# A change to a kernel

A Trainium2 kernel in raw Bass. Each change is traced through the code before it is run; then its result is given, and at the end why.

## The inputs

From the reference program:

~~~python
D_MODEL = 2048
BATCH = 1
SEQ = 256
DEPTH = 1
D_CONV = D_MODEL // 2
CONV_GROUPS = 16
CONV_WIDTH = 3
D_ATTN = D_MODEL - D_CONV
N_HEADS = 8
HEAD_DIM = D_ATTN // N_HEADS
D_MIX = D_CONV + D_ATTN
D_IN = 4 * D_CONV + 4 * D_ATTN
MOBA_BLOCK = 256
MOBA_TOPK = 3
Q_CHUNK = 64
EPS = 1e-6
CONV_WIDTH_2 = D_MODEL // 2
CONV_KERNEL = 31
SSM_WIDTH = D_MODEL // 2
SSM_GROUP = 16
SSM_GROUPS = SSM_WIDTH // SSM_GROUP
SSM_STATE = 64
N_BRANCHES = 2
IN_WIDTH = 2 * CONV_WIDTH_2 + SSM_WIDTH + N_BRANCHES * D_MODEL
PEER_HEADS = 8
PEER_KEYS = 128
PEER_EXPERTS = PEER_KEYS * PEER_KEYS
PEER_QDIM = 256
PEER_HALF = PEER_QDIM // 2
PEER_TOPK = 16
PEER_TOKEN_BLOCK = 128
RMS_EPS = 1e-6
LN_EPS = 1e-5
DT_MIN = 1e-3
DT_MAX = 1e-1
_drawn_inputs = setup_inputs
def setup_inputs(seed=0):
    out = dict(first_inputs(seed))
    for name, value in second_inputs(seed + 1).items():
        if name != "x":
            out[name + "_2"] = value
    return out
def setup_inputs(seed=0):
    import zlib
    import numpy as np
    out = dict(_drawn_inputs(seed))
    spreads = {}
    factors = {'norm_mix_2': 3.772,
     'b_gate_2': 26.162,
     'conv_b_dw_2': 13.373,
     'conv_ln_g_2': 13.105,
     'conv_ln_b_2': 24.348,
     'ssm_a_re_2': 64.0,
     'ssm_a_im_2': 19.653,
     'ssm_log_dt_2': 20.602,
     'ssm_b_re_2': 31.662,
     'ssm_b_im_2': 31.44,
     'ssm_c_re_2': 32.6,
     'ssm_c_im_2': 30.749,
     'norm_final_2': 20.167,
     'norm_ffn_2': 13.841}
    for name, (base, spread) in spreads.items():
        noise = np.random.default_rng([zlib.crc32(name.encode()), seed]).standard_normal(out[name].shape)
        drawn = base * np.exp(spread * noise) if base else spread * noise
        out[name] = __import__('jax').numpy.asarray(drawn.astype(out[name].dtype))
    for name, factor in factors.items():
        out[name] = (out[name] * factor).astype(out[name].dtype)
    return out
~~~

## The kernel

This version passes the check below. Parts that the changes do not touch are left out, as marked.

~~~python
from contextlib import ExitStack, contextmanager
import concourse.bass as bass
import concourse.mybir as mybir
F32 = mybir.dt.float32
F32R = mybir.dt.float32r
I32 = mybir.dt.int32
U32 = mybir.dt.uint32
ALU = mybir.AluOpType
ACT = mybir.ActivationFunctionType
AX_X = mybir.AxisListType.X
P = 128
T = 256
TT = T // P
D = 2048
KD = D // P
HALF = D // 2
KH = HALF // P
HEADS = 8
HEAD_DIM = P
EPS = 1e-6
LN_EPS = 1e-5
GROUPS, STATE, GCH = 64, 64, 16
PAIRS = GROUPS // 2
HPAIRS = PAIRS // 2
CHUNK = 16
# ... lines 26 to 34 stand in the diff
PSLOTS = 2
SQ = 4
TILE_IN = 0
TILE_OUT = TILE_IN + 64
# ... lines 39 to 42 left out
TILE_WQ = TILE_OUT2 + 16
TILES = TILE_WQ + 16
# ... lines 45 to 61 left out
class Chain:
# ... lines 63 to 73 left out
    def loop(self, start, end, steps):
        before = self.n
        with self.eng.Fori(start, end) as i:
            self.base, self.n = i * steps + (before - start * steps), 0
            yield i
            assert self.n == steps, (self.n, steps)
        self.base, self.n = 0, before + (end - start) * steps
def build(nc, d):
    ctx = ExitStack()
    with ctx:
        def sb(name, shape, dt=F32):
            return ctx.enter_context(nc.sbuf_tensor(name, shape, dt))
        def sem(name):
# ... lines 87 to 97 stand in the diff
        norm_ws = sb("norm_ws", [P, 2048])
        ident = sb("ident", [P, P])
        ones = sb("ones", [P, P])
        params = sb("params", [P, 512])
        lam_f = sb("lam_f", [P, 4, PAIRS])
        powers = sb("powers", [P, 2, CHUNK, PAIRS])
        small = sb("small", [P, 64])
        ps = ctx.enter_context(nc.psum_tensor("ps", [P, 8, 512], F32))
        slots_f = slots[:, :, :].rearrange("p a b -> p (a b)")
        x_f = x_t[:, :, :].rearrange("p a b -> p (a b)")
        op_a, op_b = opnd[:, 0], opnd[:, 1]
        def slot(s, n=1):
            if isinstance(s, int):
                return slots_f[:, s * T:(s + n) * T]
            return slots_f[:, bass.ds(s * T, n * T)]
# ... lines 113 to 115 left out
        eps_c, ln_eps_c = small[:, 0:1], small[:, 1:2]
        att_nmax, att_max, att_sum, att_rsum = small[:, 2:4], small[:, 4:6], small[:, 6:8], small[:, 8:10]
        out_ss, out_sd, out_rs = small[:, 10:12], small[:, 12:14], small[:, 14:16]
# ... lines 119 to 131 left out
        h_tok = work[:, 0:4096].rearrange("p (a b) -> p a b", a=TT)
        y_tok = work[:, 4096:8192].rearrange("p (a b) -> p a b", a=TT)
        vec = slots_f[:, 60 * T:62 * T].rearrange("p (a b) -> p a b", a=4)
        bt = slots_f[:, 56 * T:64 * T].rearrange("p (c a b) -> p c a b", c=2, a=KH)
        ct = slots_f[:, 48 * T:56 * T].rearrange("p (c a b) -> p c a b", c=2, a=KH)
        subk = slots_f[:, SUBK0 * T:(SUBK0 + 8) * T].rearrange("p (a b) -> p a b", a=16)
        subt = slots_f[:, SUBT0 * T:(SUBT0 + 8) * T].rearrange("p (a b) -> p a b", a=16)
        key_s = x_f.rearrange("p (t a b) -> p t a b", t=TT, a=16)
        diag = x_f[:, 0:2048].rearrange("p (a b) -> p a b", a=16)
        gain_b = x_f[:, 2048:4096]
        tk = slots_f[:, TOPK0 * T:64 * T]
# ... lines 143 to 145 left out
        tk_pos, tk_hi, tk_lo = (tk[:, 1152 + 128 * n:1280 + 128 * n].bitcast(U32) for n in range(3))
        tk_hif, tk_lof, tk_e1, tk_e2 = (tk[:, 1536 + 128 * n:1664 + 128 * n] for n in range(4))
        picks = tk[:, 2048:2304].bitcast(U32)
        gates, dots, pick_w = tk[:, 2304:2560], tk[:, 2560:2816], tk[:, 2816:3072]
# ... lines 150 to 160 stand in the diff
        ps_v = ps[:, 0:4, :]
        x_in = [sem(f"x_in{t}") for t in range(TT)]
        raw_landed = [sem(f"raw_landed{b}") for b in range(NSLAB)]
        vec_in, ssm_in, b_in, c_in, subk_in, gain_in = (sem(n) for n in ("vec_in", "ssm_in", "b_in", "c_in", "subk_in", "gain_in"))
# ... lines 165 to 167 left out
        proj_done, proj_freed = sem("proj_done"), sem("proj_freed")
        w_high_ready, w_low_ready = sem("w_high_ready"), sem("w_low_ready")
        o_high_ready, o_low_ready = sem("o_high_ready"), sem("o_low_ready")
        misc_done, misc_freed = sem("misc_done"), sem("misc_freed")
# ... lines 172 to 184 left out
        picks_ready, best_ready, best_exp, dots_ready, gelu_ready, w_ready, diag_ready = (
            sem(n) for n in ("picks_ready", "best_ready", "best_exp", "dots_ready", "gelu_ready", "w_ready", "diag_ready"))
        zero_ready = sem("zero_ready")
        gathered = [sem(f"gathered{n}") for n in range(ROWS)]
        row_free = [sem(f"row_free{n}") for n in range(ROWS)]
        v_summed, v_read, y_ready, out_squared, out_rooted, normed, stored = (
            sem(n) for n in ("v_summed", "v_read", "y_ready", "out_squared", "out_rooted", "normed", "stored"))
        def freed(n):
            return n + PSLOTS
        M_X = 0
        M_VEC = M_X + 8
        M_LAM = M_VEC + 1
        M_BC = M_LAM + 1
# ... lines 198 to 205 stand in the diff
            for t in range(TT):
                sp.dma_start(x_tok0[:, t, :], d["x"][0, t * P:(t + 1) * P, :]).then_inc(x_in[t], 16)
            def matrix(name):
                return d[name][0].rearrange("(k p) n -> p k n", p=P)
            w_in, w_out, w_in2, w_val, w_gate, w_cv, w_out2, w_q = (matrix(n) for n in (
                "w_in", "w_out", "w_in_2", "ssm_w_val_2", "ssm_w_gate_2", "conv_w_out_2", "w_out_2", "peer_w_q_2"))
            def load(w, col, last_tile):
                at = len(slab_ends)
                if at >= NSLAB:
                    sp.wait_ge(proj_done, slab_ends[at - NSLAB])
                n = SLAB // w.shape[1]
                sp.dma_start(w_raw[:, at % NSLAB, :].rearrange("p (k n) -> p k n", n=n),
                             w[:, :, col:col + n]).then_inc(raw_landed[at % NSLAB], 16)
                slab_ends.append(last_tile)
# ... lines 220 to 243 left out
            sp.wait_ge(picks_ready, len(HEAD_PARTS) + 1)
            sp.dma_start(gain_b, d["norm_final_2"].partition_broadcast(P)).then_inc(gain_in, 16)
            for t in range(TT):
                for half in range(2):
                    cols = slice(half * HALF, (half + 1) * HALF)
                    sp.wait_ge(normed, 2 * t + half + 1)
                    sp.dma_start(d["out"][0, t * P:(t + 1) * P, cols], y_tok[:, t, cols]).then_inc(stored, 16)
            sp.wait_ge(stored, 16 * 2 * TT)
        @block.gpsimd
        def _(pool):
            nc.gpsimd.memset(ident[:, :], 0.0).then_inc(consts_set, 1)
            nc.gpsimd.memset(ones[:, :], 1.0).then_inc(consts_ready, 1)
            pool.wait_ge(consts_set, 1)
            nc.gpsimd.affine_select(out=ident[:, :], in_=ident[:, :], compare_op=ALU.not_equal, fill=1.0, base=0,
                                    pattern=[[-1, P]], channel_multiplier=1).then_inc(consts_ready, 1)
            nc.gpsimd.memset(c_diag, 0.0).then_inc(cdiag_cleared, 1)
            for k in range(KD):
                pool.wait_ge(o_high_ready, k + 1)
                nc.gpsimd.tensor_tensor(o_low[:, k, :], op_a[:, k, :], o_high[:, k, :], ALU.subtract).then_inc(o_low_ready, 1)
            pool.wait_ge(misc_done, M_X + 8)
# ... lines 264 to 266 left out
                nc.gpsimd.affine_select(out=mask[:, lo:lo + P], in_=mask[:, lo:lo + P], compare_op=ALU.is_ge,
                                        fill=-3.0e38, base=0, pattern=[[-1, P]],
                                        channel_multiplier=1).then_inc(mask_ready, 1)
            pool.wait_ge(merged, KD)
# ... lines 271 to 295 stand in the diff
            def tile(tile0, t, operand, order=None, ready=None):
                kts = operand.shape[1]
                per = SLAB // kts // P
                n = t % per
                if n == 0:
                    pe.wait_ge(raw_landed[len(slabs) % NSLAB], 16 * (len(slabs) // NSLAB + 1))
                    slabs.append(tile0 + t)
                w = w_raw[:, (len(slabs) - 1) % NSLAB, :].rearrange("p (k n) -> p k n", k=kts)[:, :, n * P:(n + 1) * P]
                pe.wait_ge(proj_freed, tile0 + t + 1)
                order = list(range(kts)) if order is None else order
                for k in order:
                    if ready is not None:
                        pe.wait_ge(*ready(k))
                    mm = nc.tensor.matmul(ps_p[:, t % PSLOTS, :], w[:, k, :], operand[:, k, :], start=(k == order[0]),
                                          stop=(k == order[-1]))
                mm.then_inc(proj_done, 1)
            def split_product(i, order=None, ready=None):
                t = split_tile(i)
                slabs.append(t)
                at = split_slab(i) % NSLAB
                high = w_high[:, i % NHIGH, :].rearrange("p (k n) -> p k n", k=KD)
# ... lines 317 to 327 left out
                for k in order:
                    mm = nc.tensor.matmul(out, low[:, k, :], o_high[:, k, :], start=False, stop=(k == order[-1]))
                mm.then_inc(proj_done, 1)
            def misc_bank(m, first):
                pe.wait_ge(misc_freed, m if first else m - 1)
                return ps_m[:, m % 2, :]
            def sum_square(n, count, q0, r):
# ... lines 335 to 337 left out
                nc.tensor.matmul(ps_n[:, 0:T], ones[:, :], sq[:, n % SQ, :], start=(n == 0),
                                 stop=(n == count - 1), skip_group_check=True).then_inc(sq_summed, 1)
# ... lines 340 to 344 left out
            for g in range(4):
                for t in range(TT):
# ... lines 347 to 349 left out
                    bank = misc_bank(m, m == 0) if m >= 2 else ps_m[:, m % 2, :]
                    for j in range(4):
                        k = 4 * g + j
                        tr = nc.tensor.transpose(bank[:, j * P:(j + 1) * P], x_tok0[:, t, k * P:(k + 1) * P], ident[:, :])
                    tr.then_inc(misc_done, 1)
            pe.wait_ge(vec_in, 16 * 14)
            bank = misc_bank(M_VEC, True)
            for j, n in enumerate((90, 64, 124, 124)):
                tr = nc.tensor.transpose(bank[:, j * P:j * P + n], vec[0:n, j, :], ident[0:n, 0:n])
            tr.then_inc(misc_done, 1)
            for n in range(KD):
                sum_square(n, KD, 0, 1)
            for t in range(24):
                split_product(SPLIT_IN + t, ready=(lambda k: k + 1) if t == 0 else None)
                if t == LAM_AFTER:
                    pe.wait_ge(ssm_coef, 1)
                    bank = misc_bank(M_LAM, True)
                    for j in range(4):
                        tr = nc.tensor.transpose(bank[:, j * P:j * P + PAIRS],
                                                 slot(56 + j // 2)[0:PAIRS, (j % 2) * P:(j % 2 + 1) * P], ident[0:PAIRS, 0:PAIRS])
                    tr.then_inc(misc_done, 1)
            for head in range(HEADS):
# ... lines 372 to 378 left out
                for j in range(2):
                    tr = nc.tensor.transpose(ps_o[:, j * P:(j + 1) * P], att_v[:, j * P:(j + 1) * P], ident[:, :])
                tr.then_inc(v_turned, 1)
# ... lines 382 to 387 left out
                for j in range(3):
                    tr = nc.tensor.transpose(ps_pt[:, j * P:(j + 1) * P], att_p[:, j * P:(j + 1) * P], ident[:, :])
                tr.then_inc(probs_turned, 1)
# ... lines 391 to 403 left out
            for t in range(16):
# ... lines 405 to 411 left out
                for u in range(2 * (t - 4), 2 * (t - 3)) if 4 <= t < 8 else ():
                    bank = misc_bank(M_BC + u, u == 0)
                    c, half = (u // 2) % 2, u % 2
                    for j in range(4):
                        a = 4 * half + j
                        src = b_diag[:, c, 4 * a:4 * a + 4, :].rearrange("p r h -> p (r h)") if u < 4 else c_diag[:, c, a, :]
                        tr = nc.tensor.transpose(bank[:, j * P:(j + 1) * P], src, ident[:, :])
                    tr.then_inc(misc_done, 1)
# ... lines 420 to 423 left out
            def ssm_inputs(half):
                pe.wait_ge(proj_freed, freed(TILE_IN2 + 8))
                for n in range(HPAIRS):
                    pr = HPAIRS * half + n
                    a, j = pr // 4, pr % 4
                    bank = misc_bank(M_BU[half] + n, n == 0)
                    for c in range(2):
                        mm = nc.tensor.matmul(bank[:, c * T:(c + 1) * T], bt[32 * j:32 * j + 32, c, a, :],
                                              slot(SSM0 + a)[32 * j:32 * j + 32, :], start=True, stop=True)
                    mm.then_inc(misc_done, 1)
            def ssm_outputs(half):
                pe.wait_ge(scanned, half + 1)
                for n in range(4):
                    a = 4 * half + n
                    bank = misc_bank(M_CY[half] + n, n == 0)
                    for j in range(4):
                        for c in range(2):
                            mm = nc.tensor.matmul(bank[32 * j:32 * j + 32, 0:T], ct[:, c, a, 32 * j:32 * j + 32],
                                                  xs[:, c, 4 * n + j, :], start=(c == 0), stop=(c == 1))
                    mm.then_inc(misc_done, 1)
            pe.wait_ge(misc_freed, M_BC + 8)
# ... lines 445 to 454 left out
            for t in range(32):
                tile(TILE_VG, t, op_b[:, 0:KH, :], ready=(lambda k: (z_ready, k + 1)) if t == 0 else None)
                if t == LN_MEAN:
                    pe.wait_ge(conv_done, 1)
                    pe.wait_ge(rooted, 12)
                    for n in range(KH):
                        mm = nc.tensor.matmul(ps_n[:, 0:T], ones[:, :], slot(CONV0 + n), start=(n == 0), stop=(n == KH - 1))
                    mm.then_inc(centred, 1)
# ... lines 463 to 466 left out
            for t in range(16):
                tile(TILE_CV, t, op_b[:, KH:KD, :], ready=(lambda k: (conv_act, k + 1)) if t == 0 else None)
            for t in range(16):
                split_product(SPLIT_OUT2 + t, ready=(lambda k: 2 * KD + k + 1) if t == 0 else None)
                if 11 <= t < 15:
# ... lines 472 to 474 left out
                    bank = misc_bank(M_SUB + u, u == 0)
                    for j in range(4):
                        tr = nc.tensor.transpose(bank[:, j * P:(j + 1) * P], subk[:, 4 * u + j, :], ident[:, :])
                    tr.then_inc(misc_done, 1)
# ... lines 479 to 516 stand in the diff
                mm.then_inc(v_summed, 1)
        @block.scalar
        def _(act):
            def act_copy(dst, src):
                return nc.scalar.activation(dst, src, ACT.Copy)
            def row(j, r, src, n):
                act.dma_start(vec[r:r + n, j, :], src).then_inc(vec_in, 16)
# ... lines 524 to 544 left out
            def split_high(i):
                s = split_slab(i)
                act.wait_ge(raw_landed[s % NSLAB], 16 * (s // NSLAB + 1))
                if i >= NHIGH:
                    act.wait_ge(proj_done, split_tile(i - NHIGH) + 1)
                act_copy(w_high[:, i % NHIGH, :], w_raw[:, s % NSLAB, :]).then_inc(w_high_ready, 1)
            def square(n, q0, src):
                if q0 + n >= SQ:
                    act.wait_ge(sq_summed, q0 if n < SQ else q0 + n - SQ + 1)
                nc.scalar.activation(sq[:, n % SQ, :], src, ACT.Square).then_inc(squared, 1)
            def root(r, q_end, width, eps=eps_c, summed=sq_summed):
# ... lines 556 to 558 left out
                nc.scalar.activation(sdev[:, 0:T], ps_n[:, 0:T], ACT.Sqrt, bias=eps, scale=1.0 / width).then_inc(rooted, 1)
            def read_out(tile0, n, dst, func=ACT.Copy, **kw):
                act.wait_ge(proj_done, tile0 + (n + 1))
                return nc.scalar.activation(dst, ps_p[:, n % PSLOTS, :], func, **kw).then_inc(proj_freed, 1)
            for n in range(KD):
                act.wait_ge(misc_freed, M_X + TT * (n // 4 + 1))
# ... lines 565 to 569 left out
            for k in range(KD):
                act.wait_ge(h_scaled, k + 1)
                act_copy(o_high[:, k, :], op_a[:, k, :]).then_inc(o_high_ready, 1)
            act.wait_ge(cdiag_cleared, 1)
            for c, name in enumerate(("ssm_c_re_2", "ssm_c_im_2")):
                src = d[name][0].rearrange("(a g) h p -> g h a p", g=8)
                for g in range(8):
                    act.dma_start(c_diag[GCH * g:GCH * g + GCH, c, :, STATE * (g % 2):STATE * (g % 2) + STATE],
                                  src[g]).then_inc(c_in, 16)
            act.wait_ge(misc_done, M_X + 8)
# ... lines 580 to 585 left out
            def head_inputs(head):
# ... lines 587 to 589 left out
                act_copy(att_v, slot(head + V0)).then_inc(v_copied, 1)
            def one_head(head):
                act.wait_ge(head_summed, head + 1)
                act.wait_ge(rstd_ready, head + 1)
                nc.scalar.activation(sdev, ps_n, ACT.Sqrt, bias=eps_c, scale=1.0 / HEAD_DIM).then_inc(rooted, 1)
# ... lines 595 to 599 left out
                for j, (lo, hi) in enumerate(((0, P), (P, 3 * P))):
                    act.wait_ge(nmax_ready, head + 1)
                    nc.scalar.activation(att_p[:, lo:hi], att_s[:, lo:hi], ACT.Exp, bias=att_nmax[:, j:j + 1],
                                         scale=HEAD_DIM ** -0.5, accum_out=att_sum[:, j:j + 1]).then_inc(exp_ready, 1)
# ... lines 604 to 606 left out
                act_copy(att_pt, ps_pt).then_inc(pt_ready, 1)
# ... lines 608 to 613 left out
                act_copy(slot(head + Q0), ps_o).then_inc(out_ready, 1)
# ... lines 615 to 635 left out
            act.wait_ge(proj_done, TILE_OUT)
            for k in range(KD):
# ... lines 638 to 641 left out
                src, dst = (Q0 + k, KH + k) if k < KH else (HC0 + k - KH, k - KH)
                act_copy(o_high[:, dst, :], slot(src)).then_inc(o_high_ready, 1)
            def out_squares(tile0, split0, q0, first, per, first_bank, bank_out):
                for n in range(KD):
# ... lines 646 to 651 left out
                    for u in range(per * (n - first), per * (n - first + 1)) if first <= n < first + 4 else ():
                        act.wait_ge(misc_done, first_bank + u + 1)
                        dst, scale = bank_out(u)
                        nc.scalar.activation(dst, ps_m[:, (first_bank + u) % 2, :], ACT.Copy, scale=scale).then_inc(misc_freed, 1)
            def ssm_matrix(u):
                c, half = (u // 2) % 2, u % 2
                dst = (bt if u < 4 else ct)[:, c, 4 * half:4 * half + 4, :].rearrange("p a b -> p (a b)")
# ... lines 659 to 663 left out
            def ssm_inputs(half):
                for n in range(HPAIRS):
                    m = M_BU[half] + n
                    act.wait_ge(misc_done, m + 1)
                    act_copy(xs[:, :, n, :], ps_m[:, m % 2, :].rearrange("p (c t) -> p c t", c=2)).then_inc(misc_freed, 1)
# ... lines 669 to 687 left out
            for n in range(32):
# ... lines 689 to 694 left out
                if n == LN_MEAN:
                    act.wait_ge(centred, 1)
                    act.wait_ge(rstd_ready, 12)
                    nc.scalar.activation(sdev[:, 0:T], ps_n[:, 0:T], ACT.Copy, scale=1.0 / HALF).then_inc(rooted, 1)
# ... lines 699 to 702 left out
                elif n == LN_VAR:
                    root(14, 56, HALF, ln_eps_c)
                elif n == LN_OUT:
                    for k in range(KH):
                        act.wait_ge(ln_scaled, k + 1)
                        nc.scalar.activation(op_b[:, KH + k, :], slot(CONV0 + k), ACT.Silu,
                                             bias=params[:, C_LNB + k:C_LNB + k + 1]).then_inc(conv_act, 1)
            act.wait_ge(proj_done, TILE_CV)
            for k in range(KD):
                if k == KH:
                    for n in range(2):
                        split_high(SPLIT_OUT2 + n)
                    act.wait_ge(proj_done, TILE_OUT2)
                act.wait_ge(merged, k + 1)
                act_copy(o_high[:, k, :], op_a[:, k, :]).then_inc(o_high_ready, 1)
            def keys_out(u):
                return subt[:, 4 * u:4 * u + 4, :].rearrange("p a b -> p (a b)"), 1.0
# ... lines 720 to 735 stand in the diff
                act.wait_ge(best_ready, t + 1)
                nc.scalar.activation(gates[:, t * P:(t + 1) * P], gates[:, t * P:(t + 1) * P], ACT.Exp).then_inc(best_exp, 1)
            softmax_exp(0)
            for t in range(TT):
# ... lines 740 to 751 stand in the diff
                act.wait_ge(y_ready, t + 1)
                nc.scalar.activation(onehot, y_tok[:, t, :], ACT.Square, accum_out=out_ss[:, t:t + 1]).then_inc(out_squared, 1)
                act.wait_ge(out_squared, t + 1)
                nc.scalar.activation(out_sd[:, t:t + 1], out_ss[:, t:t + 1], ACT.Sqrt, bias=eps_c, scale=1.0 / D).then_inc(out_rooted, 1)
        @block.vector
        def _(dve):
            own = Chain(dve, dve_step)
            v = nc.vector
            v.memset(eps_c, EPS).then_inc(eps_ready, 1)
            v.memset(ln_eps_c, LN_EPS).then_inc(eps_ready, 1)
            v.memset(ps_p, 0.0).then_inc(proj_freed, PSLOTS)
            v.memset(ps_o, 0.0).then_inc(out_ready, 1)
            for g in range(4):
                for t in range(TT):
                    m = M_X + TT * g + t
                    dve.wait_ge(misc_done, m + 1)
                    v.tensor_copy(x_t[:, 4 * g:4 * g + 4, t * P:(t + 1) * P],
                                  ps_m[:, m % 2, :].rearrange("p (a b) -> p a b", a=4)).then_inc(misc_freed, 1)
            dve.wait_ge(misc_done, M_VEC + 1)
            bank = ps_m[:, M_VEC % 2, :]
            own.step(v.tensor_copy(params[:, 0:90], bank[:, 0:90]))
            own.step(v.tensor_copy(params[:, 128:192], bank[:, 128:192]))
            own.step(v.tensor_copy(params[:, C_TAP:C_TAP + 124], bank[:, 256:380]))
            v.tensor_copy(params[:, C_TAP + 124:C_TAP + 248], bank[:, 384:508]).then_inc(misc_freed, 1)
            dve.wait_ge(misc_freed, M_VEC + 1)
            def split_low(i):
                s = split_slab(i)
                dve.wait_ge(w_high_ready, i + 1)
                v.tensor_tensor(w_low[:, s % NSLAB, :], w_raw[:, s % NSLAB, :], w_high[:, i % NHIGH, :], ALU.subtract).then_inc(w_low_ready, 1)
# ... lines 781 to 892 left out
            dve.wait_ge(misc_done, M_LAM + 1)
            v.tensor_copy(lam_f[:, :, :], ps_m[:, M_LAM % 2, :].rearrange("p (a b) -> p a b", a=4)[:, :, 0:PAIRS]).then_inc(misc_freed, 1)
            dve.wait_ge(misc_freed, M_LAM + 1)
            pw = att_qk[:, 0:256], att_qk[:, 256:512]
            dve.wait_ge(misc_done, M_X + 8)
# ... lines 898 to 926 left out
            v.tensor_copy(small[:, 40:41], small[:, 0:1]).then_inc(bdiag_ready, 1)
# ... lines 928 to 997 left out
            for k in range(KD):
                src, dst = (Q0 + k, KH + k) if k < KH else (HC0 + k - KH, k - KH)
                dve.wait_ge(o_high_ready, KD + k + 1)
                v.tensor_tensor(o_low[:, dst, :], slot(src), o_high[:, dst, :], ALU.subtract).then_inc(o_low_ready, 1)
            split_low(SPLIT_OUT + 1)
            def add_residual(tile0, split0, q0):
                for n in range(KD + 2):
                    if n < KD:
                        dve.wait_ge(proj_done, tile0 + n + 1)
                        v.tensor_tensor(x_t[:, n, :], x_t[:, n, :], ps_p[:, n % PSLOTS, :], ALU.add).then_inc(proj_freed, 1)
# ... lines 1008 to 1036 left out
            def scan(half):
                dve.wait_ge(misc_freed, M_BU[half] + 16)
# ... lines 1039 to 1056 left out
                with own.loop(1, CHUNKS, 5) as k:
                    before = xs_cj[:, :, bass.ds(k - 1, 1), CHUNK - 1:CHUNK].rearrange("p (c r) k j -> p c r (k j)", c=2)
# ... lines 1059 to 1070 left out
                v.tensor_copy(small[:, 41 + half:42 + half], small[:, 0:1]).then_inc(scanned, 1)
            def skip_sum(half):
                for n in range(4):
                    a, m = 4 * half + n, M_CY[half] + n
                    dve.wait_ge(misc_done, m + 1)
                    own.do(v.scalar_tensor_tensor(out=slot(SSM0 + a), in0=slot(SSM0 + a), scalar=params[:, C_SKIP + a:C_SKIP + a + 1],
                                                  in1=ps_m[:, m % 2, 0:T], op0=ALU.mult, op1=ALU.add))
                    v.tensor_copy(small[:, 44:45], small[:, 0:1]).then_inc(ssm_sum, 1)
                    v.tensor_copy(small[:, 45:46], small[:, 0:1]).then_inc(misc_freed, 1)
# ... lines 1080 to 1083 left out
            dve.wait_ge(misc_done, M_CY[1] + 4)
# ... lines 1085 to 1087 left out
            v.tensor_copy(small[:, 51:52], small[:, 0:1]).then_inc(glu_ready, 1)
            for n in range(KH):
                last = TAPS2 - 1
# ... lines 1091 to 1112 left out
            v.tensor_copy(small[:, 43:44], small[:, 0:1]).then_inc(conv_done, 1)
# ... lines 1114 to 1116 left out
            v.tensor_copy(small[:, 46:47], small[:, 0:1]).then_inc(centred, 1)
            v.tensor_copy(small[:, 47:48], small[:, 0:1]).then_inc(rstd_ready, 1)
# ... lines 1119 to 1125 left out
            def operand_low(k):
                dve.wait_ge(o_high_ready, 2 * KD + k + 1)
                v.tensor_tensor(o_low[:, k, :], op_a[:, k, :], o_high[:, k, :], ALU.subtract).then_inc(o_low_ready, 1)
            for n in range(KD):
                dve.wait_ge(proj_done, TILE_CV + n + 1)
                v.tensor_tensor(slot(GA0 + n), slot(GA0 + n), ps_p[:, n % PSLOTS, :], ALU.mult).then_inc(proj_freed, 1)
                dve.wait_ge(proj_freed, freed(TILE_CV + n + 1))
                v.tensor_tensor(op_a[:, n, :], slot(GA0 + n), slot(GB0 + n), ALU.add).then_inc(merged, 1)
# ... lines 1134 to 1141 left out
            scale_residual(15, C_FFN, op_b)
            s4 = tk_s.rearrange("p (h c k) -> p h c k", h=PEER_H, c=2)
            def best16(src, val, idx):
                n = range(len(src))
                for half in range(2):
                    at = slice(8 * half, 8 * half + 8)
                    for m in n:
                        own.step(v.max(val[m][:, at], src[m]))
                    own.wait()
                    for m in n:
                        own.step(v.max_index(idx[m][:, at], val[m][:, at], src[m]))
                    if half == 0:
                        for m in n:
# ... lines 1155 to 1161 stand in the diff
                       [tk_iu[:, (2 * h + c) * 16:(2 * h + c + 1) * 16] for c in two])
                own.do(v.tensor_tensor(tk_cand.rearrange("p (a b) -> p a b", a=16),
                                       s4[:, h, 0, :].unsqueeze(2).broadcast_to([P, 16, 16]),
                                       s4[:, h, 1, :].unsqueeze(1).broadcast_to([P, 16, 16]), ALU.add))
                best16([tk_cand], [tk_best[:, h * 16:(h + 1) * 16]], [tk_pos[:, h * 16:(h + 1) * 16]])
            def experts(t, first, last):
                own.wait()
                dve.wait_ge(zero_ready, 1)
                n, at = (last - first) * PEER_K, slice(first * PEER_K, last * PEER_K)
                keys = slice(first * 2 * PEER_K, last * 2 * PEER_K)
                own.step(v.tensor_scalar(tk_hi[:, at], tk_pos[:, at], 4, None, ALU.logical_shift_right))
                own.step(v.tensor_scalar(tk_lo[:, at], tk_pos[:, at], 15, None, ALU.bitwise_and))
                own.do(v.tensor_copy(tk_if[:, keys], tk_iu[:, keys]))
                own.step(v.tensor_copy(tk_hif[:, at], tk_hi[:, at]))
                own.do(v.tensor_copy(tk_lof[:, at], tk_lo[:, at]))
                i4 = tk_if[:, keys].rearrange("p (h c k) -> p h c k", h=last - first, c=2)
                hot = onehot[:, 0:n * 16].rearrange("p (n a) -> p n a", a=16)
                hot4 = onehot[:, 0:n * 16].rearrange("p (h k a) -> p h k a", h=last - first, k=PEER_K)
                for c, (pos, e) in enumerate(((tk_hif, tk_e1), (tk_lof, tk_e2))):
                    own.do(v.tensor_tensor(hot, pos[:, at].unsqueeze(2).broadcast_to([P, n, 16]),
                                           iota16.unsqueeze(1).broadcast_to([P, n, 16]), ALU.is_equal))
                    own.do(v.tensor_tensor(hot4, hot4, i4[:, :, c, :].unsqueeze(2).broadcast_to([P, last - first, PEER_K, 16]), ALU.mult))
                    own.do(v.tensor_reduce(e[:, at], hot, AX_X, ALU.add))
                ids = picks[:, t * P + first * PEER_K:t * P + last * PEER_K]
                ins = v.scalar_tensor_tensor(out=ids, in0=tk_e1[:, at], scalar=float(KEYS), in1=tk_e2[:, at], op0=ALU.mult, op1=ALU.add)
                ins.then_inc(picks_ready, 1)
            def softmax(t):
                g, best = (a.rearrange("p (h k) -> p h k", h=PEER_H) for a in (gates[:, t * P:(t + 1) * P], tk_best))
                own.wait()
                v.tensor_tensor(g, best, best[:, :, 0:1].broadcast_to([P, PEER_H, PEER_K]), ALU.subtract).then_inc(best_ready, 1)
                dve.wait_ge(best_exp, t + 1)
# ... lines 1193 to 1232 stand in the diff
                for half in range(2):
# ... lines 1234 to 1254 stand in the diff
    "norm_mix_2", "w_in_2", "b_gate_2", "conv_w_dw_2", "conv_b_dw_2", "conv_ln_g_2", "conv_ln_b_2", "conv_w_out_2",
    "ssm_a_re_2", "ssm_a_im_2", "ssm_log_dt_2", "ssm_b_re_2", "ssm_b_im_2", "ssm_c_re_2", "ssm_c_im_2", "ssm_d_2",
    "ssm_w_val_2", "ssm_w_gate_2", "w_out_2", "norm_ffn_2", "peer_w_q_2", "peer_sub_keys_2", "peer_u_2", "peer_v_2",
    "norm_final_2",
]
def kernel(**inputs):
# ... lines 1261 to 1269 left out
    aps["out"] = nc.dram_tensor("out_y", (1, T, D), F32, kind="ExternalOutput").ap()
# ... lines 1271 to 1273 left out
~~~

## The check

Each version is built for the chip and then run in the instruction-level simulator with its race detector on. The run must end, and the outputs must be finite and agree with the reference within bounds. A version can fail by a data race, a semaphore race, a deadlock, NaN or inf, wrong values, a read of memory that it has not written, or a refusal by the build. The simulator fills memory that was never written with NaN and refuses most reads of bytes that still belong to an earlier tile.

## Change 1, to the kernel above

~~~diff
--- before.py
+++ after.py
@@ -26,9 +26,21 @@
 CHUNKS = T // CHUNK
 TAPS2 = 31
 PEER_H, PEER_K, KEYS = 8, 16, 128
-HEAD_PARTS = ((0, 4), (4, 7), (7, 8))
-SCORE_AFTER = [4, 5, 6, 8, 10, 12, 14, 15]
+HEAD_PARTS = ((0, 1), (1, 4), (4, 8))
+SCORE_AFTER = [1, 4, 6, 8, 10, 12, 14, 15]
+DOTS_AFTER = [3, 4, 3, 3, 4, 3, 4]
 PICKS = PEER_H * PEER_K
+EARLY_ROWS, MORE_ROWS = 7, 4
+ROWS = EARLY_ROWS + MORE_ROWS
+EARLY_PICKS = 4 * EARLY_ROWS
+def row_of(s):
+    if s < EARLY_PICKS:
+        return s % EARLY_ROWS
+    return (EARLY_ROWS + s - EARLY_PICKS) % ROWS
+ROW = [row_of(s) for s in range(4 * PICKS)]
+USES = [ROW[:s].count(ROW[s]) for s in range(4 * PICKS)]
+def uses_before(b, s):
+    return ROW[:s].count(b)
 SLAB = 2048
 NSLAB = 4
 NHIGH = 2
@@ -87,11 +99,12 @@
             return ctx.enter_context(nc.semaphore(name))
         with nc.sbuf_tensor("weight_low", [P, NSLAB, SLAB], F32R) as w_low, \
                 nc.sbuf_tensor("operand_low", [P, KD, T], F32R) as o_low, \
-                nc.sbuf_tensor("operand_high", [P, KD, T], F32R) as o_high:
+                nc.sbuf_tensor("operand_high", [P, KD, T], F32R) as o_high, \
+                nc.sbuf_tensor("weight_high", [P, NHIGH, SLAB], F32R) as w_high:
             pass
         w_raw = sb("weight_raw", [P, NSLAB, SLAB])
         opnd = sb("operand", [P, 2, KD, T])
-        w_high = sb("weight_high", [P, NHIGH, SLAB], F32R)
+        rows_high = sb("rows_high", [P, NHIGH, SLAB])
         slots = sb("slots", [P, 64, T])
         x_t = sb("residual_t", [P, KD, T])
         work = sb("work", [P, 8192])
@@ -150,11 +163,9 @@
         iota16 = tk[:, 3072:3088]
         zero_row = tk[:, 3088:3600]
         onehot = norm_ws[:, :]
-        rows = [w_raw[:, n, :] for n in range(2)] + [slots_f[:, n * D:(n + 1) * D] for n in range(6)]
-        ROWS = len(rows)
-        ROUNDS = PICKS // ROWS
-        PE_AT = range(0, ROWS, 2)
-        DVE_AT = range(1, ROWS, 2)
+        rows_a = op_a.rearrange("p a b -> p (a b)")
+        rows = [rows_high[:, n, :] for n in range(2)] + [rows_a[:, n * D:(n + 1) * D] for n in range(2)] \
+            + [slots_f[:, n * D:(n + 1) * D] for n in range(3, 6)] + [w_raw[:, n, :] for n in range(MORE_ROWS)]
         ps_p = ps[:, 0:PSLOTS, 0:T]
         ps_m = ps[:, 2:4, :]
         ps_n, ps_s, ps_pt, ps_o = ps[:, 4, :], ps[:, 5, 0:384], ps[:, 6, 0:384], ps[:, 7, 0:T]
@@ -198,8 +209,14 @@
         M_BU = [M_BC + 8, M_BC + 8 + 20]
         M_CY = [M_BU[0] + 16, M_BU[1] + 16]
         M_SUB = M_CY[1] + 4
-        M_TOK = M_SUB + 4
-        M_S = M_TOK + 16
+        M_TOK, M_S = list(range(M_SUB + 4, M_SUB + 12)), []
+        def tokens_after(n):
+            return (8, 9) if n == 1 else (10, 11) if n == 2 else (12, 13) if n == 3 else (14, 15) if n == 5 else ()
+        for n in range(16):
+            for u in tokens_after(n):
+                M_TOK.append(M_SUB + 4 + len(M_TOK) + len(M_S))
+            if n in SCORE_AFTER:
+                M_S.append(M_SUB + 4 + len(M_TOK) + len(M_S))
         block = ctx.enter_context(nc.Block())
         @block.sync
         def _(sp):
@@ -271,25 +288,24 @@
             nc.gpsimd.iota(iota16, pattern=[[1, 16]], base=0, channel_multiplier=0,
                            allow_small_or_imprecise_dtypes=True).then_inc(zero_ready, 1)
             nc.gpsimd.memset(zero_row, 0.0).then_inc(zero_ready, 1)
-            def gather(rnd, col0, table):
-                for n in range(ROWS):
-                    pool.wait_ge(row_free[n], rnd + 1)
-                    nc.gpsimd.indirect_dma_start(
-                        rows[n], None, table, bass.IndirectOffsetOnAxis(ap=picks[:, col0 + n:col0 + n + 1], axis=0),
-                    ).then_inc(gathered[n], 16)
-            for n in range(ROWS):
-                pool.sem_inc(row_free[n], 1)
-            pool.wait_ge(misc_done, M_S + PEER_H)
-            pool.wait_ge(proj_done, TILES)
-            per_head = PEER_K // ROWS
+            def gather(s, col, table):
+                b = ROW[s]
+                if USES[s] > 0:
+                    pool.wait_ge(row_free[b], USES[s])
+                nc.gpsimd.indirect_dma_start(
+                    rows[b], None, table, bass.IndirectOffsetOnAxis(ap=picks[:, col:col + 1], axis=0),
+                ).then_inc(gathered[b], 16)
             for t in range(TT):
                 for v, table in ((0, d["peer_u_2"][0]), (1, d["peer_v_2"][0])):
                     parts = [(*heads, n + 1) for n, heads in enumerate(HEAD_PARTS)] if t == v == 0 \
                         else [(0, PEER_H, len(HEAD_PARTS) + t)]
                     for first, last, ready in parts:
                         pool.wait_ge(picks_ready, ready)
-                        for i in range(first * per_head, last * per_head):
-                            gather(i + (2 * t + v) * ROUNDS, i * ROWS + t * PICKS, table)
+                        for i in range(first * PEER_K, last * PEER_K):
+                            s = (2 * t + v) * PICKS + i
+                            if s == EARLY_PICKS:
+                                pool.wait_ge(proj_done, TILES)
+                            gather(s, t * PICKS + i, table)
         @block.tensor
         def _(pe):
             slabs = []
@@ -479,38 +495,43 @@
             sum_residual(56, 15)
             def head_scores(h):
                 pe.wait_ge(proj_freed, freed(TILE_WQ + 2 * h + 2))
-                bank = misc_bank(M_S + h, h == 0)
+                bank = misc_bank(M_S[h], False)
                 for t in range(TT):
                     for c in range(2):
                         mm = nc.tensor.matmul(bank[:, (2 * t + c) * P:(2 * t + c + 1) * P],
                                               slot(2 * h + c)[:, t * P:(t + 1) * P], subt[:, 2 * h + c, :], start=True, stop=True)
                 mm.then_inc(misc_done, 1)
+            def tokens(u):
+                bank = misc_bank(M_TOK[u], u == 0)
+                src, t, g = (x_t, op_b)[u // 8], (u // 4) % 2, u % 4
+                for j in range(4):
+                    tr = nc.tensor.transpose(bank[:, j * P:(j + 1) * P], src[:, 4 * g + j, t * P:(t + 1) * P], ident[:, :])
+                tr.then_inc(misc_done, 1)
             pe.wait_ge(proj_freed, freed(TILE_WQ))
+            for u in range(8):
+                tokens(u)
             for n in range(16):
                 tile(TILE_WQ, n, op_b, ready=(lambda k: (h_scaled, 2 * KD + k + 1)) if n == 0 else None)
-                for u in range(4 * n, 4 * n + 4 if n < 4 else 4 * n):
-                    bank = misc_bank(M_TOK + u, u == 0)
-                    src, t, g = (x_t, op_b)[u // 8], (u // 4) % 2, u % 4
-                    for j in range(4):
-                        tr = nc.tensor.transpose(bank[:, j * P:(j + 1) * P], src[:, 4 * g + j, t * P:(t + 1) * P], ident[:, :])
-                    tr.then_inc(misc_done, 1)
+                for u in tokens_after(n):
+                    tokens(u)
                 if n in SCORE_AFTER:
                     head_scores(SCORE_AFTER.index(n))
             pe.wait_ge(zero_ready, 2)
-            pe.wait_ge(misc_freed, M_S + 8)
+            pe.wait_ge(misc_freed, M_S[-1] + 1)
             for t in range(TT):
                 if t > 0:
                     pe.wait_ge(v_read, t)
                 for c in range(4):
                     nc.tensor.matmul(ps_v[:, c, :], zero_row[:, 0:P], zero_row, start=True, stop=False, skip_group_check=True)
-                for i in range(ROUNDS):
-                    for j, n in enumerate(PE_AT):
-                        pe.wait_ge(diag_ready, (ROUNDS * t + i) * len(PE_AT) + j + 1)
-                        pe.wait_ge(gathered[n], (i + (2 * t + 1) * ROUNDS + 1) * 16)
-                        for c in range(4):
-                            mm = nc.tensor.matmul(ps_v[:, c, :], diag[:, n, :], rows[n][:, c * 512:(c + 1) * 512],
-                                                  start=False, stop=False, skip_group_check=True)
-                        mm.then_inc(row_free[n], 1)
+                for i in range(0, PICKS, 2):
+                    s = (2 * t + 1) * PICKS + i
+                    b = ROW[s]
+                    pe.wait_ge(diag_ready, (t * PICKS + i) // 2 + 1)
+                    pe.wait_ge(gathered[b], 16 * (USES[s] + 1))
+                    for c in range(4):
+                        mm = nc.tensor.matmul(ps_v[:, c, :], diag[:, i // 2 % 16, :], rows[b][:, c * 512:(c + 1) * 512],
+                                              start=False, stop=False, skip_group_check=True)
+                    mm.then_inc(row_free[b], 1)
                 for c in range(4):
                     mm = nc.tensor.matmul(ps_v[:, c, 0:8], zero_row[:, 0:P], zero_row[:, 0:8], start=False, stop=True,
                                           skip_group_check=True)
@@ -720,16 +741,20 @@
             out_squares(TILE_OUT2, SPLIT_OUT2, 56, 11, 1, M_SUB, keys_out)
             root(15, 2, D, summed=acc_summed)
             def scores_out(h):
-                m = M_S + h
+                m = M_S[h]
                 act.wait_ge(misc_done, m + 1)
                 act_copy(x_f.rearrange("p (t a) -> p t a", t=TT)[:, :, 2 * h * KEYS:2 * (h + 1) * KEYS],
                          ps_m[:, m % 2, :].rearrange("p (t a) -> p t a", t=TT)).then_inc(misc_freed, 1)
+            def tokens_out(u):
+                act.wait_ge(misc_done, M_TOK[u] + 1)
+                dst, t, g = (y_tok, h_tok)[u // 8], (u // 4) % 2, u % 4
+                act_copy(dst[:, t, 512 * g:512 * g + 512], ps_m[:, M_TOK[u] % 2, :]).then_inc(misc_freed, 1)
+            for u in range(8):
+                tokens_out(u)
             for n in range(16):
                 read_out(TILE_WQ, n, slot(n))
-                for u in range(4 * n, 4 * n + 4 if n < 4 else 4 * n):
-                    act.wait_ge(misc_done, M_TOK + u + 1)
-                    dst, t, g = (y_tok, h_tok)[u // 8], (u // 4) % 2, u % 4
-                    act_copy(dst[:, t, 512 * g:512 * g + 512], ps_m[:, (M_TOK + u) % 2, :]).then_inc(misc_freed, 1)
+                for u in tokens_after(n):
+                    tokens_out(u)
                 if n in SCORE_AFTER:
                     scores_out(SCORE_AFTER.index(n))
             def softmax_exp(t):
@@ -740,12 +765,12 @@
                 act.wait_ge(dots_ready, (t + 1) * PICKS)
                 nc.scalar.activation(pick_w[:, t * P:(t + 1) * P], dots[:, t * P:(t + 1) * P], ACT.Gelu_apprx_tanh).then_inc(gelu_ready, 1)
                 act.wait_ge(w_ready, t + 1)
-                for i in range(ROUNDS):
-                    for n in PE_AT:
-                        at = i * ROWS + t * P + n
-                        act.wait_ge(row_free[n], i + (2 * t + 1) * ROUNDS + 1)
-                        nc.scalar.activation(diag[:, n, :], ident[:, :], ACT.Copy,
-                                             scale=pick_w[:, at:at + 1]).then_inc(diag_ready, 1)
+                for i in range(0, PICKS, 2):
+                    if i >= 32:
+                        before = (2 * t + 1) * PICKS + i - 32
+                        act.wait_ge(row_free[ROW[before]], USES[before] + 1)
+                    nc.scalar.activation(diag[:, i // 2 % 16, :], ident[:, :], ACT.Copy,
+                                         scale=pick_w[:, t * P + i:t * P + i + 1]).then_inc(diag_ready, 1)
                 if t == 0:
                     softmax_exp(1)
                 nc.scalar.activation(small[:, 52:53], eps_c, ACT.Sqrt)
@@ -1155,7 +1180,7 @@
                             own.step(v.match_replace(src[m], val[m][:, at], src[m], -3.0e38))
                     own.wait()
             def head_picks(t, h):
-                dve.wait_ge(misc_freed, M_S + h + 1)
+                dve.wait_ge(misc_freed, M_S[h] + 1)
                 own.wait()
                 two = range(2)
                 best16([key_s[:, t, 2 * h + c, :] for c in two], [tk_s[:, (2 * h + c) * 16:(2 * h + c + 1) * 16] for c in two],
@@ -1193,40 +1218,35 @@
                 own.do(v.tensor_reduce(head_sum, g, AX_X, ALU.add))
                 own.do(v.reciprocal(head_rs, head_sum))
                 own.do(v.tensor_tensor(g, g, head_rs.unsqueeze(2).broadcast_to([P, PEER_H, PEER_K]), ALU.mult))
-            for h in range(PEER_H):
-                head_picks(0, h)
-                for first, last in HEAD_PARTS:
-                    if h == last - 1:
-                        experts(0, first, last)
-            softmax(0)
-            def dot_rows(t):
-                for i in range(ROUNDS):
-                    for n in range(ROWS):
-                        at = i * ROWS + t * P + n
-                        dve.wait_ge(gathered[n], (i + 2 * t * ROUNDS + 1) * 16)
-                        v.scalar_tensor_tensor(out=rows[n], in0=rows[n], scalar=1.0, in1=h_tok[:, t, :], op0=ALU.mult,
-                                               op1=ALU.mult, accum_out=dots[:, at:at + 1]).then_inc(row_free[n], 1)
-                for n in range(ROWS):
-                    dve.wait_ge(row_free[n], (2 * t + 1) * ROUNDS + 1)
+            def dot_row(t, i):
+                s = 2 * t * PICKS + i
+                b, at = ROW[s], t * P + i
+                dve.wait_ge(gathered[b], 16 * (USES[s] + 1))
+                v.scalar_tensor_tensor(out=rows[b], in0=rows[b], scalar=1.0, in1=h_tok[:, t, :], op0=ALU.mult,
+                                       op1=ALU.mult, accum_out=dots[:, at:at + 1]).then_inc(row_free[b], 1)
+            def weigh(t):
+                for b in range(ROWS):
+                    dve.wait_ge(row_free[b], uses_before(b, (2 * t + 1) * PICKS))
                 v.tensor_copy(small[:, 48:49], small[:, 0:1]).then_inc(dots_ready, PICKS)
                 dve.wait_ge(gelu_ready, t + 1)
                 cols = slice(t * P, (t + 1) * P)
                 v.tensor_tensor(pick_w[:, cols], pick_w[:, cols], gates[:, cols], ALU.mult).then_inc(w_ready, 1)
                 dve.wait_ge(w_ready, t + 1)
-            def add_rows(t, i):
-                for n in DVE_AT:
-                    dve.wait_ge(gathered[n], (i + (2 * t + 1) * ROUNDS + 1) * 16)
-                    at = i * ROWS + t * P + n
-                    v.scalar_tensor_tensor(out=y_tok[:, t, :], in0=rows[n], scalar=pick_w[:, at:at + 1], in1=y_tok[:, t, :],
-                                           op0=ALU.mult, op1=ALU.add).then_inc(row_free[n], 1)
-                    dve.wait_ge(row_free[n], i + (2 * t + 1) * ROUNDS + 2)
+            def add_row(t, i):
+                s = (2 * t + 1) * PICKS + i
+                b, at = ROW[s], t * P + i
+                dve.wait_ge(gathered[b], 16 * (USES[s] + 1))
+                v.scalar_tensor_tensor(out=y_tok[:, t, :], in0=rows[b], scalar=pick_w[:, at:at + 1], in1=y_tok[:, t, :],
+                                       op0=ALU.mult, op1=ALU.add).then_inc(row_free[b], 1)
+                dve.wait_ge(row_free[b], USES[s] + 1)
             def add_sums(t):
                 dve.wait_ge(v_summed, t + 1)
                 own.do(v.tensor_tensor(y_tok[:, t, :].rearrange("p (c n) -> p c n", c=4), y_tok[:, t, :].rearrange("p (c n) -> p c n", c=4),
                                        ps_v, ALU.add))
                 v.tensor_copy(small[:, 49:50], small[:, 0:1]).then_inc(v_read, 1)
+            def sums_ready():
+                v.tensor_copy(small[:, 50:51], small[:, 0:1]).then_inc(y_ready, 1)
             def finish(t):
-                v.tensor_copy(small[:, 50:51], small[:, 0:1]).then_inc(y_ready, 1)
                 dve.wait_ge(out_rooted, t + 1)
                 own.do(v.reciprocal(out_rs[:, t:t + 1], out_sd[:, t:t + 1]))
                 dve.wait_ge(gain_in, 16)
@@ -1234,21 +1254,41 @@
                     cols = slice(half * HALF, (half + 1) * HALF)
                     v.scalar_tensor_tensor(out=y_tok[:, t, cols], in0=y_tok[:, t, cols], scalar=out_rs[:, t:t + 1],
                                            in1=gain_b[:, cols], op0=ALU.mult, op1=ALU.mult).then_inc(normed, 1)
-            dve.wait_ge(misc_freed, M_S + 8)
-            dot_rows(0)
-            for i in range(ROUNDS):
-                if i == ROUNDS - 1:
+            done = 0
+            for h in range(PEER_H):
+                head_picks(0, h)
+                for first, last in HEAD_PARTS:
+                    if h == last - 1:
+                        experts(0, first, last)
+                if h < len(DOTS_AFTER):
+                    if h == 0:
+                        dve.wait_ge(misc_freed, M_TOK[11] + 1)
+                    for i in range(done, done + DOTS_AFTER[h]):
+                        dot_row(0, i)
+                    done += DOTS_AFTER[h]
+            softmax(0)
+            for i in range(done, PICKS):
+                dot_row(0, i)
+            weigh(0)
+            for i in range(1, PICKS, 2):
+                add_row(0, i)
+                if i % 8 == 7 and i // 8 < PEER_H:
+                    head_picks(1, i // 8)
+                elif i == 8 * PEER_H + 7:
                     experts(1, 0, PEER_H)
+            add_sums(0)
+            sums_ready()
+            for i in range(PICKS):
+                if i == 8:
+                    finish(0)
+                elif i == 12:
                     softmax(1)
-                if i < PEER_H:
-                    head_picks(1, i)
-                add_rows(0, i)
-            add_sums(0)
-            finish(0)
-            dot_rows(1)
-            for i in range(ROUNDS):
-                add_rows(1, i)
+                dot_row(1, i)
+            weigh(1)
+            for i in range(1, PICKS, 2):
+                add_row(1, i)
             add_sums(1)
+            sums_ready()
             finish(1)
 _INPUTS = [
     "x", "norm_gain", "w_in", "conv_w", "q_norm_gain", "k_norm_gain", "conv_out_gain", "attn_out_gain", "w_out",
~~~

### Trace

1. Hunks in order.
 - Constants: `HEAD_PARTS`, `SCORE_AFTER`, new `DOTS_AFTER`, an 11-row ring (7 early, 4 more), `ROW`, `USES`.
 - Allocation: `w_high` joins the temporary `with`; `rows_high` is new.
 - `rows`: `rows_high` (2), `op_a` (2), `slots_f` rows 3–5, `w_raw` (4).
 - `M_TOK` and `M_S` become interleaved lists.
 - GpSimd: gathers are numbered by `s`, wait on `USES[s]`, and `proj_done` is awaited only at s = 28.
 - PE: tokens 0–7 precede the WQ tiles; the weighted-sum loop steps by 2; `diag` has 16 slots.
 - ACT: matching `tokens_out`, `scores_out` and diag loop.
 - DVE: `dot_row`, `weigh`, `add_row`, `sums_ready` split out of `finish`, and a new order of the tail.

2. Allocation. Temporaries are 32, 16, 16 and 16 KiB per partition, closed by `pass`. The tensors after them are `w_raw` 32, `opnd` 32 and `rows_high` 16 KiB. The sizes line up, so `w_high` appears to share bytes with `rows_high`, `o_low` with `op_a`, `w_low` with `w_raw`. Total size does not change.

3. Are early rows still in use when gathers begin? Gather 0 waits `picks_ready` 1, from `experts(0, 0, 1)`, after `head_picks(0, 0)` with `misc_freed >= M_S[0] + 1`. That score follows WQ tiles 0 and 1 on PE. `pe.wait_ge(proj_freed, freed(TILE_WQ))` needs every out2 tile computed and read, so split operands in `w_high` and `o_low` are finished. WQ tiles read `op_b`, not `op_a`. Rows 3–5 of `slots_f` are slots 24–47; q uses slots 0–15. The value of `SUBT0` is left out, so whether `subt` avoids 24–47 cannot be confirmed here.

4. Bank numbering. The lists give u = 0–7 first, then per tile: n=1 has u 8, 9 and score 0; n=2 has u 10, 11; n=3 has u 12, 13; n=4 score 1; n=5 u 14, 15; n=6 score 2. PE and ACT both issue tokens before the score at each n, so `misc_done` and `misc_freed` count in the same order. `misc_bank(m, False)` waits `misc_freed >= m - 1`, which is the previous use of bank m % 2. Head h needs tile 2h+1: heads 0..7 come after n = 1, 4, 6, 8, 10, 12, 14, 15, against 1, 3, 5, 7, 9, 11, 13, 15. ACT reads those tiles first, so no cycle there.

5. Can `scores_out(0)` overwrite `x_t` while it is still read? It writes `x_f` after score 0, and PE has by then done tokens 0–7 (each awaited by ACT through `misc_done`) and tile 0, which waited `h_scaled` for every k. Both printed readers are past. Tokens 0–7 read a complete `x_t`, since `freed(TILE_WQ)` counts each residual add of out2.

6. Ring by hand. s = 0..27 use rows 0..6 four times; s = 28 takes row 7, s = 31 row 10, s = 32 row 0 with `USES` 4. `dot_row(0, 0)` waits `gathered[0] >= 16`; `dot_row(0, 7)` waits 32. Each gather with `USES > 0` waits `row_free[b] >= USES[s]`, so a row has one owner at a time, and each wait has the full DMA increment; the Trainium skill (DMA: Bandwidth & Descriptors) says only the full 16 means the data landed. `DOTS_AFTER` totals 3, 7, 10, 13, 17, 20, 24. The first 16 picks belong to head 0; dot 16 runs after h = 4, while heads 1–3 were published at h = 3. All 24 are below 28, so no dot needs `proj_done`. This closes.

7. `h_tok` before the first dot: `dve.wait_ge(misc_freed, M_TOK[11] + 1)` covers u = 8–11, the t = 0 half. For t = 1, `head_picks(0, 7)` waits `M_S[7] + 1`, later than u = 15.

8. `diag` slots. For i >= 32, ACT waits `row_free[ROW[before]] >= USES[before] + 1`, meaning PE's matmuls for pick i − 32 completed. For t = 1, i < 32 has no wait, but ACT reaches it only after `y_ready` 1, which follows `v_summed` 1. `diag` covers `x_f[0:2048]`, the t = 0 keys, read before `w_ready` 1. PSUM `ps_v` covers banks 0–3; PE waits `misc_freed >= M_S[-1] + 1`, and head 7 waited for all WQ tiles to be freed. Good.

9. The DVE tail. After `add_sums(0)` and `sums_ready()`, the loop is `if i == 8: finish(0)`, `elif i == 12: softmax(1)`. `finish(0)` opens with `dve.wait_ge(out_rooted, 1)`. Does ACT reach that increment without `softmax(1)`?

10. ACT for t = 0: gelu, `w_ready`, the diag loop, then `if t == 0: softmax_exp(1)`, then a Sqrt, then `act.wait_ge(y_ready, 1)`, the Square and the Sqrt that does `.then_inc(out_rooted, 1)`. `softmax_exp(1)` begins with `act.wait_ge(best_ready, 2)`. The printed source of `best_ready` is `softmax(t)`, one increment per call: `softmax(0)` gives 1, and the second comes from `softmax(1)`.

11. Values at the stop: DVE at i = 8 has done `dot_row(1, 0..7)`; `best_ready` = 1, `out_rooted` = 0, `y_ready` = 1. ACT waits `best_ready >= 2`. DVE waits `out_rooted >= 1` and issues in order, so i = 12 is never reached. ACT's stream is in order too, so its later Sqrt cannot pass the wait. Before the change, `softmax(1)` ran inside the t = 0 add loop, ahead of `finish(0)`, so the order was open; the move reverses it. Each waits on the other on every schedule.

12. Is that point reached? `experts(1, 0, 8)` runs at i = 71 of the add loop (71 = 8·8 + 7, odd), after the eight `head_picks(1, ·)` at i = 7..63, publishing `picks_ready` 4. The t = 1 gathers follow, so dots 0–7 land. `v_summed` 1 comes from PE after 64 diag matmul groups fed by ACT before `softmax_exp(1)`. Nothing stops earlier in the printed lines. SP waits on `normed`, and PE waits for `diag_ready` beyond 64, so both hang behind.

13. Weighing. The cycle between `finish(0)` and `softmax_exp(1)` is certain on every schedule. The only competing doubt is the unseen placement of `subt`, which cannot be charged. Forecast: the run stops with DVE and ACT waiting on each other.

Verdict before the run: it deadlocks (chance of passing: 3 in 100).

### Result

The version deadlocked.

~~~text
DeadlockException: Deadlock detected!
simulate(): machine quiescent with 18 timeline(s) still parked — deadlock:
  core 0 I-10354: parked on SemWait { wait: SyncWait { sync_type: semaphore, id: 169, ant_name: Some("diag_ready"), wait_mode: sem_ge_imm, wait_value: Some(65), wait_reg: None }, receive_overhead_ns: 12 }
  core 0 I-12128: parked on SemWait { wait: SyncWait { sync_type: semaphore, id: 164, ant_name: Some("best_ready"), wait_mode: sem_ge_imm, wait_value: Some(2), wait_reg: None }, receive_overhead_ns: 8 }
  core 0 I-15275: parked on SemWait { wait: SyncWait { sync_type: semaphore, id: 197, ant_name: Some("out_rooted"), wait_mode: sem_ge_imm, wait_value: Some(1), wait_reg: None }, receive_overhead_ns: 7 }
[cut]
~~~

## Trying a fix

Steps 9 to 11 found it: ACT is parked on `best_ready` 2, DVE on `out_rooted` 1, while PE at `diag_ready` 65 only follows. With ACT's order left as it is, `softmax(1)` must precede `finish(0)`; swapping the two calls supplies that and keeps both inside the dot loop.

~~~diff
--- before.py
+++ after.py
@@ -1281,7 +1281,7 @@
             for i in range(PICKS):
                 if i == 8:
+                    softmax(1)
+                elif i == 12:
                     finish(0)
-                elif i == 12:
-                    softmax(1)
                 dot_row(1, i)
             weigh(1)
~~~

At i = 8 `softmax(1)` raises `best_ready` to 2. ACT has ended its t = 0 diag loop, answers with `best_exp` 2, then finds `y_ready` 1 and reaches `out_rooted` 1 without needing `finish(0)`. No count or allocation changes, and `tk_best` is complete before the loop. The remaining risk is an older fault behind the stop, such as `subt` overlapping an early row or a wrong value in the new ring; it looks smaller than the chance of a pass. Chance of passing: 87 in 100.

The patched version passed the check.

The pass confirms that the swap removes the stop, and that nothing it hid fails the check; the patched version was not run on a chip. It cures the fault and adds no wait. It gives up four picks of earliness for `finish(0)`, which now follows `dot_row(1, 11)`, and so for the stores of t = 0. Calling `softmax(1)` just before that loop, with `finish(0)` left at i = 8, is another place to mend.

## Why change 1 failed

The rule comes from the code: each engine's stream is in order, and a wait whose count has not been reached is met only by an increment of an instruction already issued or by one that some stream can still reach. Before the change, `softmax(1)` ran in the last round of the t = 0 add loop, ahead of `finish(0)`, and that order protected the scalar line.

A chip would hang too (not run): the Trainium skill, in Debugging Trainium Hangs, lists an unsatisfiable set of semaphore waits as a cause.

The trace in hindsight. The trace's forecast was right, and steps 9 to 11 decided it. The message prints the values waited for, not the counts reached; the waits agree with the counts that step 11 gives. Step 12 expected the tensor engine to hang behind the other two, and it did.

Recounted and holding: the `DOTS_AFTER` sums 3, 7, 10, 13, 17, 20, 24; row 0 with four uses before s = 32; `experts(1, 0, PEER_H)` at i = 71.

Step 3 left `subt` open because `SUBT0` is not printed. The patched version leaves those buffers alone and passes, which settles that for the simulator. The run showed no second fault.

To carry over. When a call that posts a semaphore is moved later on one engine, list the waits it now follows and check that the engine meant to satisfy each of them does not first wait, directly or through another engine, for the moved call's own increment.
